# Hybrid attention and gated-recurrence layer followed by top-four mixture of experts

A Trainium2 kernel in raw Bass, and a series of changes to it. Each change is traced through the code, then its result is given.

The kernel takes 256 prompt tokens and 8 decode tokens through a fused input projection, windowed attention, a gated recurrence, an output projection and a layer norm, then sends each token to 4 of 32 experts. Every engine has its own instruction stream inside one `nc.Block`, and hand-written semaphores order the streams. Most weights arrive by DMA from the sync engine into the `RING` slots of `raw`; in the expert part the scalar engine copies each chunk to `hi`, and the vector and pool engines write the remainder to `lo`. The expert loop `Fori(0, blocks)` handles up to `CAP` = 64 tokens per block: the tensor engine gathers tokens with a one-hot matrix, runs the up and down projections and combines the previous block's result, which the vector engine adds into `yT`. PSUM banks are passed between engines by counts such as `gathered`, `hT_done`, `combined` and `added`.

## The inputs

The reference program's inputs, by name, type and shape:

~~~text
x_prompt: float32 [1, 256, 1024]
x_sample: float32 [8, 1, 1024]
cache_k: float32 [1, 8, 128, 2, 64]
cache_v: float32 [1, 8, 128, 2, 64]
state_conv: float32 [1, 8, 3, 1280]
state_h: float32 [1, 8, 1280]
w_in: float32 [1, 1024, 5888]
attn_sinks: float32 [1, 16]
conv_w: float32 [1, 4, 1280]
conv_b: float32 [1, 1280]
rg_wa: float32 [1, 10, 128, 128]
rg_ba: float32 [1, 1280]
rg_wx: float32 [1, 10, 128, 128]
rg_bx: float32 [1, 1280]
rg_lambda: float32 [1, 1280]
w_attn_out: float32 [1, 1024, 1024]
w_rnn_out: float32 [1, 1280, 1024]
w_out: float32 [1, 1024, 1024]
ln1_g: float32 [1, 1024]
ln1_b: float32 [1, 1024]
w_router: float32 [1, 1024, 32]
b_router: float32 [1, 32]
w_up: float32 [1, 32, 1024, 2048]
b_up: float32 [1, 32, 2048]
w_down: float32 [1, 32, 1024, 1024]
b_down: float32 [1, 32, 1024]
ln2_g: float32 [1, 1024]
ln2_b: float32 [1, 1024]
~~~

## The kernel

This version passes the check below. Parts that the changes do not touch are left out, as marked.

~~~python
from contextlib import ExitStack
import numpy as np
import concourse.bass as bass
from concourse import mybir
F32 = mybir.dt.float32
F32R = mybir.dt.float32r
I32 = mybir.dt.int32
ALU = mybir.AluOpType
ACT = mybir.ActivationFunctionType
AX = mybir.AxisListType
P = 128
D = 1024
SEQ, DECB = 256, 8
T = SEQ + DECB
KD = D // P
TILES = [(0, 128), (128, 128), (256, 8)]
NH, NKV, HD = 16, 2, 64
GROUP = NH // NKV
WIN = 128
KVW = NKV * HD
DR = 1280
RT = DR // P
CONV = 4
NE, TOPK, DFF = 32, 4, 1024
FT = 2 * DFF // P
LIMIT, SALPHA = 7.0, 1.702
ALPHA = 2.0 ** 0.25
EPS = 1e-5
PROJ = D + 2 * KVW + 2 * DR + 2 * D
CAP = 64
N_OUT = 11
CHAIN = 16
MAXOVER = 16
NB = NE + MAXOVER
NCOL = NB + 2
BIG = 4096.0
INVALID = 1e30
RING = 6
SLOT = 2048
SPLITS = 4
UPC = 8
NG = 4
ON_POOL = (2, 6, 10)
ON_DVE = tuple(i for i in range(12) if i not in ON_POOL)
C_ID, C_STACK, C_TRI, C_IOTA, C_DIST = 0, 128, 192, 320, 448
C_TDIST = C_DIST + 512
C_SLOPE = C_TDIST + 128
C_OV = C_SLOPE + 1
C_EIDX = C_OV + MAXOVER
C_W = C_EIDX + 1
# ... lines 51 to 68 left out
def slope(h):
    return float(np.float32(2.0) ** np.float32(-8.0 * (h + 1) / NH))
def plan():
    def cols(base, width):
        return [("win", base + 256 * i) for i in range(width // 256)]
# ... lines 74 to 76 left out
    def section(names, base, width):
        for i, c in enumerate(cols(base, width)):
            chunks.append(c)
            for half in range(2):
                tiles.append((names, 2 * i + half, len(chunks) - 1, half))
# ... lines 82 to 108 left out
def build(nc, a):
    chunks, tiles, order, NPC = plan()
    NCH = len(chunks)
    CH_AO, CH_RO, CH_OUT, CH_LN, CH_BUP = NPC, NPC + 4, NPC + 12, NPC + 16, NPC + 17
    NT1 = len(tiles)
    N_GATES = max(n for n in range(NT1) if tiles[n][0] == "i") + 1
    def flat(name):
        ap = a[name]
        return ap[0]
    with ExitStack() as whole:
        def sb(name, shape, dt=F32, scope=whole):
            return scope.enter_context(nc.sbuf_tensor(name, shape, dt))
        def sem(name):
            return whole.enter_context(nc.semaphore(name))
        bank = [whole.enter_context(nc.psum_tensor(f"bank{i}", [P, 512], F32)) for i in range(8)]
# ... lines 124 to 332 left out
        def slot(c):
            return raw[:, c % RING, :]
        def loads(c):
            return sum(2 if chunks[x][0] == "ln1" else 1 for x in range(c % RING, min(c + 1, NCH), RING)) \
                + sum(2 if (x - NCH) % 12 < UPC else 1 for x in range(NCH, c + 1) if x % RING == c % RING)
        def chunk_ready(e, c):
            e.wait_ge(loaded[c % RING], 16 * loads(c))
        def low_ready(e, i, b):
            if i in ON_POOL:
                e.wait_ge(lo_pool_ready, b * len(ON_POOL) + (ON_POOL.index(i) + 1))
            else:
                e.wait_ge(lo_ready, b * len(ON_DVE) + (ON_DVE.index(i) + 1))
        TURN_TO = (0, 1, 6, 7, 0)
        LOGITS = (5, 4, 1)
        CBANK = (6, 7)
        LOADED0 = [16 * loads(NCH + i) for i in range(12)]
        PER_BLOCK = [16 * (loads(NCH + i + 12) - loads(NCH + i)) for i in range(12)]
        block = whole.enter_context(nc.Block())
        @block.sync
        def _(sp):
# ... lines 353 to 372 left out
            for t in range(2):
                sp.dma_start(xtok[:, t, :], a["x_prompt"][0, t * P:(t + 1) * P, :]).then_inc(s_x, 16)
            sp.dma_start(xtok[0:DECB, 2, :], a["x_sample"][:, 0, :]).then_inc(s_x, 16)
            for c, (kind, at0) in enumerate(chunks):
                if c >= RING:
# ... lines 378 to 396 left out
            def moe_chunk(i, row0):
                c = NCH + i
                if i < UPC:
                    j, half = i // 2, i % 2
                    for h in range(2):
                        src = w_up[bass.ds(row0 + half * 512, 512), h, j, :].rearrange("(k p) n -> p k n", p=P)
                        dst = slot(c).rearrange("p (k h n) -> p k h n", k=4, h=2)[:, :, h, :]
                        sp.dma_start(dst, src).then_inc(loaded[c % RING], 16)
                    return
                src = w_down[bass.ds(row0 + (i - UPC) * 256, 256), :].rearrange("(k p) n -> p k n", p=P)
                dst = slot(c).rearrange("p (k n) -> p k n", k=2)
                sp.dma_start(dst, src).then_inc(loaded[c % RING], 16)
# ... lines 409 to 430 left out
            for t, (t0, n) in enumerate(TILES):
                sp.wait_ge(fin_ready, t + 1)
                dst = a["o_yp"][0, t0:t0 + n, :] if t < 2 else a["o_ys"][:, 0, :]
                sp.dma_start(dst, xtok[0:n, t, :]).then_inc(y_out, 16)
            sp.wait_ge(y_out, 48)
        @block.gpsimd
        def _(pool):
# ... lines 438 to 457 left out
            with pool.Fori(0, blocks) as b:
                for i in ON_POOL:
                    pool.wait_ge(hi_ready, b * 12 + (i + 1))
                    pool.tensor_tensor(lo[:, i % SPLITS, :], slot(NCH + i), hi[:, i % SPLITS, :].bitcast(F32),
                                       ALU.subtract).then_inc(lo_pool_ready, 1)
        @block.scalar
        def _(act):
# ... lines 465 to 479 left out
            act.dma_start(wr[:, :, :], flat("w_router").rearrange("(k p) e -> p k e", p=P)).then_inc(s_bd, 16)
            act.dma_start(brb[:, :], a["b_router"].partition_broadcast(P)).then_inc(s_bd, 16)
            def turned_x(g, frm, ready, done):
                act.wait_ge(ready, g + 1)
                if g < 4:
                    t, d0 = g // 2, 4 * (g % 2)
                    act.activation(xT[:, d0:d0 + 4, t * P:(t + 1) * P],
                                   bank[frm][:, :].rearrange("p (d n) -> p d n", d=4), ACT.Copy).then_inc(done, 1)
                else:
                    act.activation(xT[:, :, SEQ:T], bank[frm][:, 0:64].rearrange("p (d n) -> p d n", d=KD),
                                   ACT.Copy).then_inc(done, 1)
            for g in range(5):
                turned_x(g, g, x_turned, xT_ready)
            def exps(h):
                act.wait_ge(max_ready, h + 1)
                for blk in range(2):
                    last = act.activation(lg[:, h % 2, blk, :], lg[:, h % 2, blk, :], ACT.Exp,
                                          bias=negm[:, blk, h:h + 1], accum_out=rsum[:, blk, h:h + 1])
                last.then_inc(probs_ready, 1)
            for what, n in order:
# ... lines 500 to 548 left out
                elif what == "gate" and n == 0:
                    act.wait_ge(tile_evac, N_GATES)
                    act.activation(rg[:, :, :], rg[:, :, :], ACT.Sigmoid).then_inc(gates_done, 1)
                    act.wait_ge(gates_done, 1)
                    act.wait_ge(lam_ready, 1)
                    act.wait_ge(s_os, 1)
                    for n_ in range(RT):
                        act.activation(sg[:, n_, :], rg[:, n_, :], ACT.Tanh, scale=lamt[:, 7, n_:n_ + 1])\
                            .then_inc(tanh_done, 1)
                    act.activation(ig[:, :, :], ig[:, :, :], ACT.Sigmoid).then_inc(gates_done, 1)
                elif what == "gate":
                    act.wait_ge(tanh_done, RT)
# ... lines 561 to 590 left out
            act.wait_ge(tile_evac, NT1)
            act.activation(ga[:, :, :], ga[:, :, :], ACT.Sigmoid).then_inc(gates_done, 1)
            act.activation(gb[:, :, :], gb[:, :, :], ACT.Sigmoid).then_inc(gates_done, 1)
            for g, (c0, w) in enumerate(((0, 512), (512, 512), (1024, 256))):
                act.wait_ge(pack_turned, g + 1)
                act.activation(rows[:, c0:c0 + w], bank[5 + g][0:20, 0:w], ACT.Copy).then_inc(rows_ready, 1)
            def root(t, ready, done):
                n = TILES[t][1]
                act.wait_ge(ready, t + 1)
                act.activation(sd[0:n, t:t + 1], mv[0:n, t, 1:2], ACT.Sqrt, bias=epsc[0:n, :]).then_inc(done, 1)
            for t, (_, n) in enumerate(TILES):
                root(t, var_ready, sd_ready)
                for g in ((0, 1), (2, 3), (4,))[t]:
                    turned_x(g, TURN_TO[g], x1_turned, x1T_ready)
                act.activation(xh[0:n, t, :], xtok[0:n, t, :], ACT.Copy).then_inc(xh_ready, 1)
            for t, (_, n) in enumerate(TILES):
                act.wait_ge(top_ready, t + 1)
                act.activation(rt[0:n, 5, t, :], lgt[0:n, t, :], ACT.Exp, bias=rsm[0:n, 0, t:t + 1])\
                    .then_inc(exp_ready, 1)
            act.wait_ge(table_ready, 1)
            blocks = act.value_load(tablei[0:1, NB:NB + 1], min_val=NE, max_val=NB)
            def take_gather(count):
                act.wait_ge(gathered, count)
                for h in range(2):
                    ins = act.activation(gx[:, h * 512:(h + 1) * 512], bank[6 + h][:, :], ACT.Copy)
                ins.then_inc(gx_ready, 1)
            def take_turned(count):
                act.wait_ge(gx_turned, count)
                for h in range(2):
                    ins = act.activation(xg[:, 4 * h:4 * h + 4, :],
                                         bank[6 + h][:, :].rearrange("p (d n) -> p d n", d=4), ACT.Copy)
                ins.then_inc(xg_ready, 1)
            def take_gt(count):
                act.wait_ge(gated_turned, count)
                act.activation(gt[:, :], bank[7][:, 0:T], ACT.Copy).then_inc(gt_ready, 1)
            def take_y(before):
                act.wait_ge(split_free, before * 12 + SPLITS)
                for j in range(2):
                    act.activation(ysb[:, j * 512:(j + 1) * 512], bank[4 + j][:, :], ACT.Copy).then_inc(y_ready, 1)
            act.activation(warm[:, :], warm[:, :], ACT.Sigmoid)
            take_gather(1)
            take_turned(1)
            with act.Fori(0, blocks) as b:
                def split(i):
                    c = NCH + i
                    act.wait_ge(split_free, b * 12 + (i + 1))
                    act.wait_ge(loaded[c % RING], b * PER_BLOCK[i] + LOADED0[i])
                    act.activation(hi[:, i % SPLITS, :], slot(c), ACT.Copy).then_inc(hi_ready, 1)
                def take_up(j):
                    act.wait_ge(split_free, b * 12 + (SPLITS + 2 * j + 2))
                    if j >= 2:
                        act.wait_ge(hT_done, b * NG + (j - 1))
                    act.activation(hsb[:, j % 2, :], bank[j % 2][:, :], ACT.Copy).then_inc(up_taken, 1)
                def sigmoid(j):
                    act.wait_ge(glu_ready, b * NG + (j + 1))
                    act.activation(sig[:, j % 2, :, :], glin[:, j % 2, 0:2, :], ACT.Sigmoid, scale=SALPHA)\
                        .then_inc(sig_ready, 1)
                split(0)
                split(1)
                split(2)
                take_y(b)
                split(3)
                split(4)
                take_up(0)
                split(5)
                take_gt(b + 2)
                split(6)
                take_up(1)
                split(7)
                sigmoid(0)
                split(8)
                take_up(2)
                split(9)
                sigmoid(1)
                split(10)
                sigmoid(2)
                take_up(3)
                split(11)
                take_gather(b + 2)
                sigmoid(3)
# ... lines 671 to 676 left out
        def _(pe):
            pe.wait_ge(s_const, 16)
            pe.wait_ge(s_x, 48)
            def turn_x(g, to, done):
                if g < 4:
                    t, d0 = g // 2, 4 * (g % 2)
                    for j in range(4):
                        last = pe.transpose(bank[to][:, j * P:(j + 1) * P], xtok[:, t, (d0 + j) * P:(d0 + j + 1) * P],
                                            ident)
                else:
                    for d in range(KD):
                        last = pe.transpose(bank[to][:, d * 8:d * 8 + 8], xtok[0:DECB, 2, d * P:(d + 1) * P],
                                            ident[0:DECB, 0:DECB])
                last.then_inc(done, 1)
# ... lines 691 to 693 left out
            def scores(h):
                g, par_ = h // GROUP, h % 2
                if h == 0:
                    pe.wait_ge(kz_ready, 1)
                    pe.wait_ge(tile_evac, 10)
                if h >= 2:
                    pe.wait_ge(scores_taken, h - 1)
                for blk in range(2):
                    last = pe.matmul(bank[4 + h % 2][:, blk * 256:(blk + 1) * 256],
                                     qT[:, h // 2, blk * P:(blk + 1) * P],
                                     kz[:, 2 * g + par_, blk * P:blk * P + 256], start=True, stop=True)
                last.then_inc(scored, 1)
            def turn_probs(h):
                pe.wait_ge(probs_ready, h + 1)
                if h >= 1:
                    pe.wait_ge(pT_ready, h)
                for j, (blk, part) in enumerate(((0, 1), (1, 0), (1, 1))):
                    last = pe.transpose(bank[6][:, j * P:(j + 1) * P], lg[:, h % 2, blk, part * P:(part + 1) * P],
                                        ident)
                last.then_inc(probs_turned, 1)
            def weigh(h):
                g = h // GROUP
                pe.wait_ge(pT_ready, h + 1)
                if h >= 1:
                    pe.wait_ge(o_ready, h)
                o = bank[7][:, (h % 4) * P:(h % 4 + 1) * P]
                vv = lambda blk: vtok[:, blk, g * HD:(g + 1) * HD]
                pe.matmul(o[:, 0:HD], pT[:, h % 2, 0:P], vv(0), start=True, stop=True)
                pe.matmul(o[:, HD:P], pT[:, h % 2, P:2 * P], vv(0), start=True, stop=False)
                pe.matmul(o[:, HD:P], pT[:, h % 2, 2 * P:3 * P], vv(1), start=False, stop=True).then_inc(pv_done, 1)
# ... lines 724 to 823 left out
            pe.wait_ge(oT_ready, 4)
            for g, (n0, n1) in enumerate(((0, 4), (4, 8), (8, 10))):
                for n in range(n0, n1):
                    last = pe.transpose(bank[5 + g][0:20, (n - n0) * P:(n - n0 + 1) * P], pack[:, n, :], ident)
# ... lines 828 to 831 left out
            def mix_tile(t, k0, k1):
                t0, n = TILES[t]
                for k in range(k0, k1):
                    chunk_ready(pe, CH_OUT + k // 2)
                    w = slot(CH_OUT + k // 2).rearrange("p (k n) -> p k n", k=2)
                    for h in range(2):
                        last = pe.matmul(mix[t][h][0:n, :], ga[:, k, t0:t0 + n],
                                         w[:, k % 2, h * 512:(h + 1) * 512], start=k == 0, stop=k == KD - 1)
                if k1 == KD:
                    last.then_inc(mix_done, 1)
            def logits(t):
                t0, n = TILES[t]
                pe.wait_ge(x1T_ready, (2, 4, 5)[t])
                for k in range(KD):
                    last = pe.matmul(bank[LOGITS[t]][0:n, 0:NE], xT[:, k, t0:t0 + n], wr[:, k, :],
                                     start=k == 0, stop=k == KD - 1)
                last.then_inc(logits_done, 1)
# ... lines 849 to 863 left out
            logits(2)
            pe.wait_ge(mask_ready, 3)
            mask = lambda t, n: rt[0:n, 4, t, :]
            for t, (t0, n) in enumerate(TILES):
# ... lines 868 to 876 left out
            pe.matmul(bank[7][0:1, 16:17], ov[:, 1:2], ones[0:NE, 0:1], start=True, stop=True).then_inc(start_done, 1)
            pe.wait_ge(route_ready, 3)
            for t, (t0, n) in enumerate(TILES):
                pe.transpose(bank[0][0:NE, t0:t0 + n], rt[0:n, 6, t, :], ident[0:n, 0:n])
# ... lines 881 to 896 left out
            def gather(h):
                for part, x in ((0, xh), (1, xl)):
                    for t, (_, n) in enumerate(TILES):
                        last = pe.matmul(bank[6 + h][:, :],
                                         onehot[0:n, t, (1 - part) * CAP:(1 - part) * CAP + P],
                                         x[0:n, t, h * 512:(h + 1) * 512],
                                         start=part == 0 and t == 0, stop=part == 1 and t == 2)
                if h == 1:
                    last.then_inc(gathered, 1)
            def turn_gathered(count):
                pe.wait_ge(gx_ready, count)
                for d in range(KD):
                    last = pe.transpose(bank[6 + d // 4][:, (d % 4) * P:(d % 4 + 1) * P], gx[:, d * P:(d + 1) * P],
                                        ident)
                last.then_inc(gx_turned, 1)
            def turn_gates():
                for t, (t0, n) in enumerate(TILES):
                    last = pe.transpose(bank[7][:, t0:t0 + n], gated[0:n, t, :], ident[0:n, 0:n])
                last.then_inc(gated_turned, 1)
            def combine(tiles_, added_before):
                for d in tiles_:
                    if d >= 2:
                        pe.wait_ge(added, added_before + (d - 1))
                    pe.matmul(bank[CBANK[d % 2]][:, 0:T], ysb[:, d * P:(d + 1) * P], gt[:, :], start=True, stop=True)\
                        .then_inc(combined, 1)
            pe.wait_ge(onehot_ready, 1)
            pe.wait_ge(xh_ready, 3)
            pe.wait_ge(xl_ready, 3)
            gather(0)
            gather(1)
# ... lines 927 to 930 left out
            with pe.Fori(0, blocks) as b:
# ... lines 932 to 960 left out
                def turn_up(j):
                    pe.wait_ge(up_taken, b * NG + (j + 1))
                    pe.wait_ge(hT_taken, b * NG + (j + 1))
                    for f in range(4):
                        last = pe.transpose(bank[2 + j % 2][:, f * P:(f + 1) * P], hsb[:, j % 2, f * P:(f + 1) * P],
                                            ident)
                    last.then_inc(hT_done, 1)
# ... lines 968 to 986 left out
                combine((7,), b * 8)
                pe.wait_ge(onehot_ready, b + 2)
                pe.wait_ge(added, b * 8 + 7)
                gather(0)
# ... lines 991 to 1006 left out
            pe.wait_ge(added, blocks * 8 + 8)
            for t, (t0, n) in enumerate(TILES):
                for h in range(2):
                    o = bank[2 * t + h][0:n, :]
                    pe.matmul(o, gateT[:, t0:t0 + n], bdown[:, h * 512:(h + 1) * 512], start=True, stop=False)
                    for j in range(4):
                        last = pe.matmul(o[:, j * P:(j + 1) * P], yT[:, 4 * h + j, t0:t0 + n], ident,
                                         start=False, stop=j == 3)
                last.then_inc(final_done, 1)
        @block.vector
        def _(dve):
            steps = [0]
            def link(ins):
                steps[0] += 1
                ins.then_inc(v, 1)
                dve.wait_ge(v, steps[0])
            link(dve.memset(warm[:, :], 0.0))
            link(dve.memset(epsc[:, :], EPS))
            link(dve.memset(kz[:, :, :], 0.0))
# ... lines 1026 to 1034 left out
            L = lambda i: lamt[:, i, :]
            link(dve.tensor_scalar(L(0), lam, -1.0, None, ALU.mult))
            dve.tensor_tensor(L(1), lam, L(0), ALU.max).then_inc(lam_in, 1)
            dve.wait_ge(lam_exp, 1)
            link(dve.tensor_scalar(L(3), L(2), 2.0, None, ALU.add))
            link(dve.reciprocal(L(3), L(3)))
            link(dve.tensor_tensor(L(3), L(2), L(3), ALU.mult))
            link(dve.tensor_tensor(L(4), L(3), L(3), ALU.mult))
            link(dve.memset(L(5), 1.0 / 19.0))
            for k in range(17, 0, -2):
                link(dve.tensor_tensor(L(5), L(5), L(4), ALU.mult))
                link(dve.tensor_scalar(L(5), L(5), 1.0 / k, None, ALU.add))
            link(dve.tensor_tensor(L(5), L(5), L(3), ALU.mult))
            link(dve.tensor_scalar(L(0), L(0), 0.0, None, ALU.max))
            link(dve.scalar_tensor_tensor(out=L(5), in0=L(5), scalar=2.0, in1=L(0), op0=ALU.mult, op1=ALU.add))
            link(dve.tensor_scalar(L(6), L(5), -8.0, None, ALU.mult))
            dve.tensor_scalar(L(7), L(5), 8.0, None, ALU.mult).then_inc(lam_ready, 1)
            dve.wait_ge(tile_evac, 2)
            for g in range(2):
# ... lines 1054 to 1057 left out
            def softmax_head(h):
                dve.wait_ge(scored, h + 1)
                if h >= 2:
                    dve.wait_ge(probs_turned, h - 1)
                link(dve.scalar_tensor_tensor(out=lg[:, h % 2, :, :].rearrange("p b n -> p (b n)"),
                                              in0=const[:, C_DIST:C_DIST + 512], scalar=-slope(h),
                                              in1=bank[4 + h % 2][:, :], op0=ALU.mult, op1=ALU.add)
                     )
                dve.tensor_reduce(rmax[:, h % 2, :], lg[:, h % 2, :, :], AX.X, ALU.max).then_inc(scores_taken, 1)
                dve.wait_ge(scores_taken, h + 1)
                dve.tensor_scalar(negm[:, :, h], rmax[:, h % 2, :], sink[:, h:h + 1], -1.0, ALU.max, ALU.mult)\
                    .then_inc(max_ready, 1)
# ... lines 1070 to 1086 left out
            def recurrence():
                dve.wait_ge(tanh_done, RT)
                link(dve.tensor_copy(pack[:, :, 0:3], xrp[:, :, SEQ:SEQ + 3]))
                link(dve.tensor_scalar(den[:, :, :], sg[:, :, :], 1.0, None, ALU.add))
                link(dve.reciprocal(den[:, :, :], den[:, :, :]))
                dve.tensor_tensor(sg[:, :, :], sg[:, :, :], den[:, :, :], ALU.mult).then_inc(ratio_ready, 1)
                dve.wait_ge(gates_done, 2)
# ... lines 1094 to 1106 left out
            for what, n in order:
# ... lines 1108 to 1118 left out
                elif what == "sample" and n == 1:
# ... lines 1120 to 1126 left out
                    link(ins)
                    link(dve.tensor_reduce(srow[:, 0, :], slog, AX.X, ALU.max))
                    link(dve.tensor_scalar(srow[:, 0, :], srow[:, 0, :], sinkc[:, 0:1], None, ALU.max))
                    dve.tensor_scalar(srow[:, 1, :], srow[:, 0, :], -1.0, sinkc[:, 0:1], ALU.mult, ALU.add)
                    dve.tensor_tensor(slog, slog, srow[:, 0, :].unsqueeze(2).broadcast_to([NH, DECB, P]),
                                      ALU.subtract).then_inc(s_sm, 1)
                    dve.wait_ge(s_ex, 2)
                    link(dve.tensor_reduce(srow[:, 2, :], slog, AX.X, ALU.add))
                    link(dve.tensor_tensor(srow[:, 2, :], srow[:, 2, :], srow[:, 1, :], ALU.add))
                    link(dve.reciprocal(srow[:, 3, :], srow[:, 2, :]))
                    dve.tensor_tensor(slog, slog, srow[:, 3, :].unsqueeze(2).broadcast_to([NH, DECB, P]),
                                      ALU.mult).then_inc(s_pn, 1)
# ... lines 1139 to 1148 left out
                if what == "step" and n == NH + 1:
# ... lines 1150 to 1154 left out
                    link(dve.tensor_tensor(esk[:, :, :], esk[:, :, :], rsum[:, :, :], ALU.add))
                    link(dve.reciprocal(esk[:, :, :], esk[:, :, :]))
                    dve.wait_ge(o_ready, NH)
                    for blk in range(2):
# ... lines 1159 to 1172 left out
            def moments(t, psums, var_sem):
                n = TILES[t][1]
                for h in range(2):
                    x = xtok[0:n, t, h * 512:(h + 1) * 512]
                    link(dve.scalar_tensor_tensor(out=x, in0=x, scalar=ALPHA, in1=psums[h][0:n, :],
                                                  op0=ALU.mult, op1=ALU.add))
                    link(dve.bn_stats(stats[0:n, t, h * 6:h * 6 + 6], x))
                dve.bn_aggr(mv[0:n, t, :], stats[0:n, t, :]).then_inc(var_sem, 1)
            def normalise(t, sd_sem, g_row, b_row, done):
                n = TILES[t][1]
                x = xtok[0:n, t, :]
                dve.wait_ge(sd_sem, t + 1)
                link(dve.reciprocal(rstd[0:n, t:t + 1], sd[0:n, t:t + 1]))
                link(dve.tensor_scalar(x, x, mv[0:n, t, 0:1], rstd[0:n, t:t + 1], ALU.subtract, ALU.mult))
                link(dve.tensor_tensor(x, x, g_row[0:n, :], ALU.mult))
                dve.tensor_tensor(x, x, b_row[0:n, :], ALU.add).then_inc(done, 1)
            R = lambda i, t, n: rt[0:n, i, t, :]
            def select(t):
                n = TILES[t][1]
                dve.wait_ge(logits_done, t + 1)
                l = lgt[0:n, t, :]
                v4 = m8[0:n, t, TOPK - 1:TOPK]
                link(dve.tensor_tensor(l, bank[LOGITS[t]][0:n, 0:NE], brb[0:n, :], ALU.add))
                link(dve.max(m8[0:n, t, :], l))
                dve.tensor_scalar(rsm[0:n, 0, t:t + 1], m8[0:n, t, 0:1], -1.0, None, ALU.mult).then_inc(top_ready, 1)
                dve.tensor_scalar(R(1, t, n), l, v4, None, ALU.is_equal)
                link(dve.tensor_scalar(R(0, t, n), l, v4, None, ALU.is_gt))
                link(dve.tensor_reduce(rsm[0:n, 1, t:t + 1], R(0, t, n), AX.X, ALU.add))
                link(dve.tensor_scalar(rsm[0:n, 1, t:t + 1], rsm[0:n, 1, t:t + 1], -1.0, float(TOPK),
                                       ALU.mult, ALU.add))
                link(dve.tensor_tensor_scan(R(2, t, n), ones[0:n, 0:NE], R(1, t, n), 0.0, ALU.mult, ALU.add))
                link(dve.scalar_tensor_tensor(out=R(3, t, n), in0=R(2, t, n), scalar=rsm[0:n, 1, t:t + 1],
                                              in1=R(1, t, n), op0=ALU.is_le, op1=ALU.mult))
                dve.tensor_tensor(R(4, t, n), R(0, t, n), R(3, t, n), ALU.add).then_inc(mask_ready, 1)
            chunk_ready(dve, CH_LN)
            dve.wait_ge(s_bd, 32)
            mixed = [(bank[4], bank[5]), (bank[6], bank[7]), (bank[2], bank[3])]
            for t in range(3):
                dve.wait_ge(mix_done, t + 1)
                moments(t, mixed[t], var_ready)
                normalise(t, sd_ready, slot(CH_LN)[:, 0:D], slot(CH_LN)[:, D:2 * D], x1_ready)
                if t == 1:
                    select(0)
                    dve.memset(onehot[:, :, :].bitcast(F32), 0.0)
            select(1)
            select(2)
            dve.memset(yT[:, :, :], 0.0)
            dve.wait_ge(mask_ready, 3)
            for t, (_, n) in enumerate(TILES):
                dve.wait_ge(exp_ready, t + 1)
                link(dve.tensor_tensor(R(5, t, n), R(5, t, n), R(4, t, n), ALU.mult))
                link(dve.tensor_reduce(rsm[0:n, 2, t:t + 1], R(5, t, n), AX.X, ALU.add))
                link(dve.reciprocal(rsm[0:n, 3, t:t + 1], rsm[0:n, 2, t:t + 1]))
                link(dve.tensor_scalar(R(7, t, n), R(5, t, n), rsm[0:n, 3, t:t + 1], None, ALU.mult))
            dve.wait_ge(count_done, 1)
            for t, (_, n) in enumerate(TILES):
                link(dve.scalar_tensor_tensor(out=R(6, t, n), in0=bank[6][0:n, t * NE:(t + 1) * NE], scalar=BIG,
                                              in1=R(4, t, n), op0=ALU.add, op1=ALU.mult))
                dve.tensor_scalar(R(6, t, n), R(6, t, n), BIG, None, ALU.subtract).then_inc(route_ready, 1)
            count = bank[7][0:NE, 0:1]
            link(dve.tensor_scalar(ov[:, 2:3], count, float(CAP), None, ALU.is_gt))
            for j in range(2, 5):
                src, dst = (j, j + 1) if j < 4 else (4, 1)
                ins = dve.scalar_tensor_tensor(out=ov[:, dst:dst + 1], in0=count, scalar=float(j * CAP),
                                               in1=ov[:, src:src + 1], op0=ALU.is_gt, op1=ALU.add)
                if j < 4:
                    link(ins)
                else:
                    ins.then_inc(over_ready, 1)
            dve.wait_ge(start_done, 1)
            dve.wait_ge(over_ready, 1)
            oi = const[0:NE, C_OV:C_OV + MAXOVER]
            link(dve.tensor_copy(ov[:, 5:6], bank[7][0:NE, 8:9]))
            link(dve.tensor_tensor(ov[:, 6:7], ov[:, 5:6], ov[:, 1:2], ALU.add))
            link(dve.tensor_scalar(ohw[:, 0, :], oi, ov[:, 5:6], None, ALU.is_ge))
            link(dve.scalar_tensor_tensor(out=ohw[:, 1, :], in0=oi, scalar=ov[:, 6:7], in1=ohw[:, 0, :],
                                          op0=ALU.is_lt, op1=ALU.mult))
            link(dve.tensor_scalar(ohw[:, 2, :], oi, ov[:, 5:6], None, ALU.subtract))
            link(dve.tensor_scalar(ohw[:, 2, :], ohw[:, 2, :], -float(CAP), -float(CAP), ALU.mult, ALU.add))
            dve.memset(negj[:, 0:NE], 0.0)
            dve.tensor_tensor(negj[:, NE:NB], ohw[:, 2, :], ohw[:, 1, :], ALU.mult)
            dve.tensor_copy(selm[:, 0:NE], ident[0:NE, 0:NE])
            dve.tensor_copy(selm[:, NE:NB], ohw[:, 1, :])
            dve.wait_ge(xh_ready, 3)
            for t, (_, n) in enumerate(TILES):
                dve.tensor_tensor(xl[0:n, t, :], xtok[0:n, t, :], xh[0:n, t, :].bitcast(F32), ALU.subtract)\
                    .then_inc(xl_ready, 1)
            dve.memset(bank[4][:, :], 0.0).then_inc(y_cleared, 1)
            dve.wait_ge(route_turned, 1)
            dve.tensor_copy(posmT[:, :], bank[0][0:NE, 0:T])
            dve.tensor_copy(gateT[:, :], bank[1][0:NE, 0:T]).then_inc(routeT_ready, 1)
            dve.wait_ge(table_done, 1)
            for t, (_, n) in enumerate(TILES):
                dve.tensor_copy(posb[0:n, 1:1 + NB, t], bank[2][0:n, t * NB:(t + 1) * NB])
                dve.tensor_copy(gateb[0:n, 1:1 + NB, t], bank[3][0:n, t * NB:(t + 1) * NB])
            for half in range(2):
                dst = bup[:, :, :].rearrange("p (j h f) n -> p j h f n", j=NG, h=2)[:, :, half, :, :]
                dve.tensor_scalar(dst, bank[5 + half][:, 0:8 * NB].rearrange("p (j f n) -> p j f n", j=NG, f=2),
                                  float(half), None, ALU.add)
            dve.tensor_copy(tablei[0:1, 0:NB], bank[7][0:1, 32:32 + NB])
            link(dve.tensor_scalar(tablei[0:1, NB:NB + 1], bank[7][0:1, 16:17], float(NE), None, ALU.add))
            dve.memset(bank[5][:, :], 0.0).then_inc(y_cleared, 1)
            dve.wait_ge(y_cleared, 2)
            dve.wait_ge(s_out, 16 * N_OUT)
            def one_hot(col, done):
                for t, (_, n) in enumerate(TILES):
                    ins = dve.tensor_scalar(onehot[0:n, t, CAP:2 * CAP], iota[0:n, 0:CAP], posb[0:n, col, t], None, ALU.is_equal)
                ins.then_inc(done, 1)
            def gates(col, done):
                for t, (_, n) in enumerate(TILES):
                    ins = dve.tensor_scalar(gated[0:n, t, :], iota[0:n, :], posb[0:n, col, t], gateb[0:n, col, t],
                                            ALU.is_equal, ALU.mult)
                ins.then_inc(done, 1)
            def add(d, count):
                dve.wait_ge(combined, count)
                dve.tensor_tensor(yT[:, d, :], yT[:, d, :], bank[CBANK[d % 2]][:, 0:T], ALU.add)\
                    .then_inc(added, 1)
            one_hot(bass.ds(1, 1), onehot_ready)
            dve.sem_inc(hT_taken, 2)
            dve.sem_inc(table_ready, 1)
            blocks = dve.value_load(tablei[0:1, NB:NB + 1], min_val=NE, max_val=NB)
            with dve.Fori(0, blocks) as b:
                inner = [0]
                def chain(ins):
                    inner[0] += 1
                    ins.then_inc(vm, 1)
                    dve.wait_ge(vm, b * CHAIN + inner[0])
                def split(i):
                    if i in ON_POOL:
                        return
                    dve.wait_ge(hi_ready, b * 12 + (i + 1))
                    dve.tensor_tensor(lo[:, i % SPLITS, :], slot(NCH + i), hi[:, i % SPLITS, :].bitcast(F32),
                                      ALU.subtract).then_inc(lo_ready, 1)
                def clamp(j):
                    dve.wait_ge(hT_done, b * NG + (j + 1))
                    ps = bank[2 + j % 2][:, :].rearrange("p (f n) -> p f n", f=4)
                    o = glin[:, j % 2, :, :]
                    chain(dve.tensor_tensor(o, ps[:, :, 0:CAP],
                                            bup[:, 4 * j:4 * j + 4, bass.ds(b, 1)].broadcast_to([P, 4, CAP]), ALU.add))
                    dve.tensor_tensor(o, o, ps[:, :, CAP:P], ALU.add).then_inc(hT_taken, 1)
                    dve.wait_ge(hT_taken, b * NG + (j + 3))
                    dve.tensor_scalar(o[:, 0:2, :], o[:, 0:2, :], LIMIT, None, ALU.min).then_inc(glu_ready, 1)
                    dve.tensor_scalar(o[:, 2:4, :], o[:, 2:4, :], LIMIT + 1, None, ALU.min).then_inc(lin_ready, 1)
                def activate(j):
                    dve.wait_ge(sig_ready, b * NG + (j + 1))
                    dve.wait_ge(lin_ready, b * NG + (j + 1))
                    o = act_[:, j % 2, :, :]
                    high, low = at[:, 2 * j:2 * j + 2, 0:CAP], at[:, 2 * j:2 * j + 2, CAP:P]
                    chain(dve.tensor_tensor(o, glin[:, j % 2, 0:2, :], sig[:, j % 2, :, :], ALU.mult))
                    chain(dve.scalar_tensor_tensor(out=o, in0=glin[:, j % 2, 2:4, :], scalar=1.0 - LIMIT, in1=o,
                                                   op0=ALU.max, op1=ALU.mult))
                    chain(dve.tensor_copy(high, o))
                    dve.tensor_tensor(low, o, high.bitcast(F32), ALU.subtract).then_inc(at_ready, 1)
                def adds(*tiles_):
                    for d in tiles_:
                        add(d, b * 8 + (d + 1))
                split(0)
                split(1)
                split(2)
                dve.wait_ge(gated_turned, b + 1)
                gates(bass.ds(b, 1), gated_ready)
                split(3)
                split(4)
                dve.wait_ge(gathered, b + 1)
                one_hot(bass.ds(b + 2, 1), onehot_ready)
                split(5)
                clamp(0)
                split(6)
                adds(0, 1)
                adds(2)
                split(7)
                activate(0)
                clamp(1)
                adds(3, 4)
                split(8)
                adds(5)
                activate(1)
                adds(6)
                split(9)
                split(10)
                clamp(2)
                adds(7)
                activate(2)
                clamp(3)
                split(11)
                activate(3)
                assert inner[0] == CHAIN
            dve.wait_ge(gated_turned, blocks + 1)
            gates(bass.ds(blocks, 1), gated_ready)
            for d in range(KD):
                add(d, blocks * 8 + (d + 1))
            dve.wait_ge(ln2_loaded, 48)
            for t in range(3):
                dve.wait_ge(final_done, t + 1)
                moments(t, (bank[2 * t], bank[2 * t + 1]), var2_ready)
                normalise(t, sd2_ready, raw[:, 0, 0:D], raw[:, 0, D:2 * D], fin_ready)
INS = ["x_prompt", "x_sample", "cache_k", "cache_v", "state_conv", "state_h", "w_in", "attn_sinks", "conv_w", "conv_b",
       "rg_wa", "rg_ba", "rg_wx", "rg_bx", "rg_lambda", "w_attn_out", "w_rnn_out", "w_out", "ln1_g", "ln1_b",
       "w_router", "b_router", "w_up", "b_up", "w_down", "b_down", "ln2_g", "ln2_b"]
OUTS = [("o_yp", (1, SEQ, D)), ("o_ys", (DECB, 1, D)), ("o_kp", (1, 1, WIN, NKV, HD)), ("o_vp", (1, 1, WIN, NKV, HD)),
        ("o_cp", (1, 1, CONV - 1, DR)), ("o_hp", (1, 1, DR)), ("o_ks", (1, DECB, WIN, NKV, HD)),
        ("o_vs", (1, DECB, WIN, NKV, HD)), ("o_cs", (1, DECB, CONV - 1, DR)), ("o_hs", (1, DECB, DR))]
def kernel(**inputs):
# ... lines 1376 to 1379 left out
    for name in INS + ["consts"]:
        x = constants() if name == "consts" else np.ascontiguousarray(inputs[name])
        arrays["in_" + name] = x
        aps[name] = nc.dram_tensor("in_" + name, x.shape, mybir.dt.from_np(x.dtype), kind="ExternalInput").ap()
    for name, shape in OUTS:
        aps[name] = nc.dram_tensor("out_" + name, shape, F32, kind="ExternalOutput").ap()
    build(nc, aps)
    r = run_bass_kernel_spmd(nc, [arrays], core_ids=[0])
    return tuple(r.results[0]["out_" + name] for name, _ in OUTS)
~~~

## The check

Each version is built for the chip and then run in the instruction-level simulator with its race detector on. The run must end, and the outputs must be finite and agree with the reference within bounds. A version can fail by a data race (a PSUM bank conflict among them), a semaphore race, a deadlock, NaN or inf, wrong values, a read of memory that it has not written, or a refusal by the build. The simulator fills memory that was never written with NaN and refuses most reads of bytes that still belong to an earlier tile.

## Change 1, to the kernel above

~~~diff
--- before.py
+++ after.py
@@ -627,7 +627,6 @@
                 act.wait_ge(split_free, before * 12 + SPLITS)
                 for j in range(2):
                     act.activation(ysb[:, j * 512:(j + 1) * 512], bank[4 + j][:, :], ACT.Copy).then_inc(y_ready, 1)
-            act.activation(warm[:, :], warm[:, :], ACT.Sigmoid)
             take_gather(1)
             take_turned(1)
             with act.Fori(0, blocks) as b:
@@ -645,6 +644,7 @@
                     act.wait_ge(glu_ready, b * NG + (j + 1))
                     act.activation(sig[:, j % 2, :, :], glin[:, j % 2, 0:2, :], ACT.Sigmoid, scale=SALPHA)\
                         .then_inc(sig_ready, 1)
+                act.activation(warm[:, :], warm[:, :], ACT.Sigmoid)
                 split(0)
                 split(1)
                 split(2)
@@ -1328,7 +1328,6 @@
                         add(d, b * 8 + (d + 1))
                 split(0)
                 split(1)
-                split(2)
                 dve.wait_ge(gated_turned, b + 1)
                 gates(bass.ds(b, 1), gated_ready)
                 split(3)
@@ -1337,7 +1336,6 @@
                 one_hot(bass.ds(b + 2, 1), onehot_ready)
                 split(5)
                 clamp(0)
-                split(6)
                 adds(0, 1)
                 adds(2)
                 split(7)
@@ -1349,7 +1347,6 @@
                 activate(1)
                 adds(6)
                 split(9)
-                split(10)
                 clamp(2)
                 adds(7)
                 activate(2)
~~~

The change moves the scalar engine's Sigmoid on `warm` from before the block loop to the top of its body, and deletes the vector engine's calls `split(2)`, `split(6)` and `split(10)`. Two things are to be checked: whether the deleted calls contributed no instruction, wait or `lo_ready` increment, and whether each iteration's in-place access to `warm` is ordered after every earlier write of it.

In the vector engine's `split`, `if i in ON_POOL:` and its `return` stand before the wait on `hi_ready` and before the subtraction that increments `lo_ready`, and `ON_POOL = (2, 6, 10)`. The three calls emitted nothing. The nine that remain are 0, 1, 3, 4, 5, 7, 8, 9 and 11, so an iteration still adds `len(ON_DVE)` = 9 to `lo_ready`, as `low_ready` expects.

`link(dve.memset(warm[:, :], 0.0))` waits on `v` before the vector engine can reach `dve.sem_inc(table_ready, 1)`, and the scalar engine passes `act.wait_ge(table_ready, 1)` before the loop. The first Sigmoid is therefore behind the memset.

Within an iteration, `take_up(3)` follows that Sigmoid and increments `up_taken`. `turn_up(3)` waits for it and raises `hT_done`; `clamp(3)` waits for that and raises `glu_ready`; the scalar engine's `sigmoid(3)` waits for that. The Trainium skill's PSUM page calls ScalarE's queue strict FIFO, so this chain covers the write of `warm` before the next iteration touches it.

Verdict: it passes the check.

Result: the version passed the check.

## Change 2, on top of change 1

This one passes the check and is taken as given; a later change starts from it.

~~~diff
--- before.py
+++ after.py
@@ -1298,8 +1298,6 @@
                     ins.then_inc(vm, 1)
                     dve.wait_ge(vm, b * CHAIN + inner[0])
                 def split(i):
-                    if i in ON_POOL:
-                        return
                     dve.wait_ge(hi_ready, b * 12 + (i + 1))
                     dve.tensor_tensor(lo[:, i % SPLITS, :], slot(NCH + i), hi[:, i % SPLITS, :].bitcast(F32),
                                       ALU.subtract).then_inc(lo_ready, 1)
~~~

## Change 3, to the kernel above

~~~diff
--- before.py
+++ after.py
@@ -1339,6 +1339,8 @@
                 clamp(0)
                 split(6)
                 adds(0, 1)
+                dve.wait_ge(gathered, b + 1)
+                one_hot(bass.ds(b + 2, 1), onehot_ready)
                 adds(2)
                 split(7)
                 activate(0)
~~~

The change adds, between `adds(0, 1)` and `adds(2)`, a second wait on `gathered` and a second identical `one_hot` call in each block iteration. Two things are to be checked: whether the tensor engine's waits on `onehot_ready` and `added` hold `gather` until the block's last `one_hot` has landed, and whether no `gather` still reads `onehot` while the second call writes it.

`one_hot` increments `onehot_ready` once per call. One call precedes the loop, so block b's two calls raise the count to 2b + 2 and 2b + 3. `pe.wait_ge(onehot_ready, b + 2)` is met by the first call when b is 0, and by earlier blocks' calls when b is 1 or more. The following line, `pe.wait_ge(added, b * 8 + 7)`, needs the block's seventh `add`. That is `adds(6)`, which the vector engine issues after the second `one_hot`, with the `vm` waits of `activate(0)` in between. The Trainium skill's PSUM page calls VectorE's queue strict FIFO, so `gather(0)` starts after both calls have landed.

The gathers before the loop bring `gathered` to 1, and `take_gather(b + 2)` uses one more per block. The added `dve.wait_ge(gathered, b + 1)` repeats a wait already passed, so earlier gathers are finished. Block b's own gather is held by `added`, behind the second write. `clamp(0)` waits on `vm` between the two writes, and both store the same values from `iota` and the same `posb` column.

Verdict: it passes the check.

Result: the version passed the check.

## Change 4, on top of change 2

~~~diff
--- before.py
+++ after.py
@@ -1192,7 +1192,7 @@
                 dve.wait_ge(logits_done, t + 1)
                 l = lgt[0:n, t, :]
                 v4 = m8[0:n, t, TOPK - 1:TOPK]
-                link(dve.tensor_tensor(l, bank[LOGITS[t]][0:n, 0:NE], brb[0:n, :], ALU.add))
+                link(dve.tensor_tensor(l, bank[5][0:n, t * NE:(t + 1) * NE], brb[0:n, :], ALU.add))
                 link(dve.max(m8[0:n, t, :], l))
                 dve.tensor_scalar(rsm[0:n, 0, t:t + 1], m8[0:n, t, 0:1], -1.0, None, ALU.mult).then_inc(top_ready, 1)
                 dve.tensor_scalar(R(1, t, n), l, v4, None, ALU.is_equal)
~~~

The change makes `select(t)` read its logits from columns `t * NE` to `(t + 1) * NE` of `bank[5]` instead of the first `NE` columns of `bank[LOGITS[t]]`. Two things are to be checked: whether `logits(t)` writes those columns of `bank[5]` before `logits_done` reaches `t + 1`, and whether no other engine accesses `bank[5]` during each read.

`logits(t)` writes `bank[LOGITS[t]][0:n, 0:NE]`, and `LOGITS = (5, 4, 1)`. With `NE` = 32, tile 0's logits fill columns 0 to 31 of `bank[5]`, which is what `select(0)` reads. Tile 1's go to `bank[4]` and tile 2's to `bank[1]`, yet `select(1)` reads columns 32 to 63 of `bank[5]` and `select(2)` columns 64 to 95. `mixed[0]` is `(bank[4], bank[5])`, so those columns hold tile 0's output projection, channels 544 to 607. The `start` matmul of `logits(0)` does not remove them: the Trainium skill's PSUM page states that it clears written-bits over the bank, not data.

Each read follows `dve.wait_ge(logits_done, t + 1)`, and matmuls complete in program order, so `logits(0)` has left `bank[5]`. After `logits(2)` the tensor engine waits for `mask_ready` at 3, which `select(2)` raises after its read. The reads are ordered and finite, but those of `select(1)` and `select(2)` are not logits.

Experts and gates of tokens 128 to 255 and of the eight decode tokens come from tile 0's projection, so `o_yp` and `o_ys` are wrong.

Verdict: it gives wrong values.

Result: the version gave wrong values.

~~~text
output 0 (1, 256, 1024): relative error 1.147e-01 (under 2e-2 is asked for); farthest at (0, 167, 455): -5.075908184051514 for 1.071608304977417
output 1 (8, 1, 1024): relative error 1.636e-01 (under 2e-2 is asked for); farthest at (2, 0, 660): -4.781079292297363 for 0.05121203511953354
output 2 (1, 1, 128, 2, 64): relative error 4.243e-07 (under 2e-2 is asked for); farthest at (0, 0, 88, 1, 17): -2.109086275100708 for -2.109088897705078
output 3 (1, 1, 128, 2, 64): relative error 4.326e-07 (under 2e-2 is asked for); farthest at (0, 0, 13, 0, 54): -1.994895339012146 for -1.9948933124542236
output 4 (1, 1, 3, 1280): relative error 4.159e-07 (under 2e-2 is asked for); farthest at (0, 0, 2, 1062): -3.986557960510254 for -3.98655366897583
[cut]
~~~
